# A change to a kernel

A Trainium2 kernel in raw Bass. Each change is traced through the code before it is run; then its result is given, and at the end why.

## The inputs

From the reference program:

~~~python
D_MODEL = 1024
BATCH = 1
SEQ = 512
DEPTH = 2
CTX_LEN = 256
GRID_W = 64
EPS = 1e-6
A_WIDTH = D_MODEL // 4
A_HEADS = 4
A_HEAD_DIM = A_WIDTH // A_HEADS
CHUNK = 128
B_WIDTH = D_MODEL // 2
B_HEADS = 4
B_V_DIM = B_WIDTH // B_HEADS
B_QK_DIM = B_V_DIM // 2
ROPE_AXIS_DIM = B_QK_DIM // 2
ROPE_THETA = 10000.0
Q_BLOCK = 128
C_WIDTH = D_MODEL // 4
C_CONV = 31
MIX_WIDTH = A_WIDTH + B_WIDTH + C_WIDTH
QK_COLS = B_HEADS * 2 * B_QK_DIM
COL_A = 0
COL_Q = COL_A + 2 * A_WIDTH
COL_K = COL_Q + QK_COLS
COL_V = COL_K + QK_COLS
COL_C = COL_V + B_WIDTH
IN_COLS = COL_C + 2 * C_WIDTH
D_FF = ((8 * D_MODEL // 3 + 127) // 128) * 128
FFN_CONV = 3
F32 = jnp.float32
HEAD_DIM = 64
A_HEADS_2 = 8
A_KV_HEADS = 2
A_GROUP = A_HEADS_2 // A_KV_HEADS
B_HEADS_2 = 8
NA_ROWS = 8
NA_COLS = 16
MLA_HEADS = 16
MLA_Q_LORA = 768
MLA_KV_LORA = 256
MLA_NOPE_DIM = 64
MLA_ROPE_DIM = 32
MLA_V_DIM = 64
D_FF_2 = 2816
CONV_WIDTH = 3
N_MOD = 6
DEEPNORM_ALPHA = (2 * DEPTH) ** 0.25
def setup_inputs(seed=0):
    out = dict(first_inputs(seed))
    for name, value in second_inputs(seed + 1).items():
        if name != "x":
            out[name + "_2"] = value
    return out
def setup_inputs(seed=0):
    import zlib
    import numpy as np
    out = dict(_drawn_inputs(seed))
    spreads = {}
    factors = {'ln_v_g': 3.447,
     'ln_v_b': 7.989,
     'b_s': 7.976,
     'q_norm_g': 6.572,
     'k_norm_g': 6.123,
     'subln_g': 2.703,
     'conv_b': 8.0,
     'ln_c_g': 4.355,
     'ln_c_b': 8.0,
     'ffn_conv_b': 5.193,
     'ctx_2': 8.0,
     'c_ctx_2': 4.069,
     'l0_q_gain_2': 8.0,
     'l0_k_gain_2': 8.0,
     'l0_rpb_2': 6.536,
     'l0_ln1_b_2': 2.817,
     'l0_conv_b_2': 8.0,
     'l0_ln2_b_2': 2.819,
     'l1_cq_gain_2': 8.0,
     'l1_ckv_gain_2': 8.0,
     'l1_w_uq_2': 5.805,
     'l1_ln1_b_2': 2.945,
     'l1_conv_b_2': 36.073,
     'l1_ln2_b_2': 2.876}
    for name, (base, spread) in spreads.items():
        noise = np.random.default_rng([zlib.crc32(name.encode()), seed]).standard_normal(out[name].shape)
        drawn = base * np.exp(spread * noise) if base else spread * noise
        out[name] = __import__('jax').numpy.asarray(drawn.astype(out[name].dtype))
    for name, factor in factors.items():
        out[name] = (out[name] * factor).astype(out[name].dtype)
    return out
~~~

## The kernel

This version passes the check below. Parts that the changes do not touch are left out, as marked.

~~~python
import math
from contextlib import ExitStack, contextmanager
import numpy as np
import concourse.bass as bass
from concourse import mybir
ALU = mybir.AluOpType
ACT = mybir.ActivationFunctionType
AX = mybir.AxisListType
F32 = mybir.dt.float32
F32R = mybir.dt.float32r
P = 128
D = 1024
DC = D // P
LAT, CTX = 512, 256
TOK = LAT + CTX
NTC = TOK // P
GRID_W = 64
EPS = 1e-6
FFC = 22
HFF = FFC // 2
# ... lines 21 to 23 left out
CONVW = LAT + PAD + CTX
YPW = CONVW + 2 * PAD
# ... lines 26 to 32 stand in the diff
    c[:, 0:128] = np.eye(P)
# ... lines 34 to 39 stand in the diff
        k, s = (i + 16, -1.0) if i % 32 < 16 else (i - 16, 1.0)
# ... lines 41 to 45 left out
    row, col = (pos // GRID_W).astype(np.float32), (pos % GRID_W).astype(np.float32)
# ... lines 47 to 61 left out
    def __init__(self, name, w, kc, cols, toks, k0=0, m=P, regular=False):
        self.name, self.w, self.kc, self.cols, self.toks, self.k0, self.m = name, w, kc, cols, toks, k0, m
# ... lines 64 to 69 left out
def build(nc, d, out):
# ... lines 71 to 76 left out
    layers = []
    for blk in range(2):
# ... lines 79 to 125 left out
    with ctx:
# ... lines 127 to 129 left out
        def place(name, shape, dt=F32, offset=None):
            nbytes = 4 * int(np.prod(shape[1:]))
            if offset is None:
                offset = at[0]
                at[0] += (nbytes + 31) // 32 * 32
            return nc.alloc_sbuf_tensor_at(name, shape, dt, offset=offset)
        def bank(name):
            return ctx.enter_context(nc.psum_tensor(name, [P, 1024], F32))
        X = place("X", [P, DC, TOK])
# ... lines 139 to 143 left out
        big = lambda c: BIG[:, c * TOK:(c + 1) * TOK]
        MH = place("MH", [P, HFF, TOK], F32R, big0)
        ML = place("ML", [P, HFF, TOK], F32R, big0 + HFF * TOK * 4)
# ... lines 147 to 155 left out
        vt0 = at[0]
# ... lines 157 to 174 stand in the diff
        MROW0 = [place(f"MROW0{i}", [P, 512], F32, vt0 + 8192 + i * 2048) for i in range(2)]
        MODN = place("MODN", [P, 96], F32, pt0 + 11776)
        MWB = [place(f"MWB{i}", [P, DC, 512], F32, big0 + i * 16384) for i in range(4)]
        MASK = place("MASK", [P, 30 * 64], F32, vt0)
        PSTG = [place(f"PSTG{i}", [P, P], F32, pt0 + 10240 + 1024 * i) for i in range(2)]
# ... lines 180 to 216 left out
        PS = [bank(f"PS{i}") for i in range(4)]
        LIN = PS[0:2]
        STAT, AUX = PS[2], PS[3]
        biasd = nc.dram_tensor("bias_rows", (64, 120 * 64), F32, kind="Internal").ap()
        def sem(name):
            return ctx.enter_context(nc.semaphore(name))
        class S:
# ... lines 224 to 232 left out
            bias_filled = sem("bias_filled")
            bias_made = sem("bias_made")
            pe_step = sem("pe_step")
# ... lines 236 to 242 stand in the diff
            c_ready = sem("c_ready")
            mod_done = sem("mod_done")
            sc_clear = sem("sc_clear")
            row0_done = sem("row0_done")
            row0_ready = sem("row0_ready")
            row_ready = sem("row_ready")
            mod_cols = sem("mod_cols")
            mod_copied = sem("mod_copied")
            mod_ready = sem("mod_ready")
            sq_ready = sem("sq_ready")
            sq_used = sem("sq_used")
# ... lines 254 to 294 left out
            lam_in = sem("lam_in")
            lam_done = sem("lam_done")
            lam_exp = sem("lam_exp")
# ... lines 298 to 323 left out
            eps_ready = sem("eps_ready")
# ... lines 325 to 339 left out
            def seen(self, sem, n=1, lag=0):
                self.taken[sem] = self.taken.get(sem, 0) + n
                return max(self.taken[sem] - lag, 0)
            def one(self, sem, at=None):
                if at is None:
                    self.made[sem] = self.made.get(sem, 0) + 1
                    at = self.made[sem]
                self.last = (sem, at)
                return 1
        PARAMS = {}
        for li, L in enumerate(layers):
# ... lines 351 to 377 left out
        def par(li, n, c=0, parts=slice(0, P)):
            part, r = PARAMS[li][0][n]
            return PCOL[parts, part, r + c:r + c + 1]
# ... lines 381 to 384 left out
        def slabs_with(li, half, name, j):
            if name == "w_in":
                return (16 + 2 * (j - 2), 17 + 2 * (j - 2)) if li == 0 and 2 <= j < 18 else ()
            if li == len(layers) - 1:
# ... lines 389 to 395 stand in the diff
# ... lines 396 to 421 left out
        def norm_chunks(name):
# ... lines 423 to 428 stand in the diff
            return e, AUX[:, 384 + 12 * (n % 2):384 + 12 * (n % 2) + e * toks // P], SM[:, 16 + 12 * (n % 2):16 + 12 * (n % 2) + e * toks // P]
        def mod_acc(L, g):
            return AUX[:, 0:256] if L == 0 else AUX[:, 512 * (g % 2):512 * (g % 2) + 256]
        def mod_columns(L, n0, n1):
            return AUX[:, 256 + n0:256 + n1] if L == 0 else STAT[:, n0:n1]
# ... lines 434 to 473 left out
        before = dict(steps=0, rounds=0, act=0, dve=0, halves=0, pool=0, weighed=0)
# ... lines 475 to 601 left out
        def _(sp):
# ... lines 603 to 647 left out
            for j in range(LAT // P):
                sp.wait_ge(S.out_copied, w.seen(S.out_copied))
                sp.dma_start(out[0, j * P:(j + 1) * P, :], BIG[:, j * D:(j + 1) * D]).then_inc(S.out_landed, 16)
            sp.wait_ge(S.out_landed, 16 * (LAT // P))
# ... lines 652 to 658 stand in the diff
                v = src.rearrange("(j p) c -> p j c", p=P)
                pool.dma_start(XSTG[:, j0 * D:(j0 + n) * D].rearrange("p (j c) -> p j c", j=n), v).then_inc(S.x_landed[j0 > 0], 16)
            def load_rows(n):
                if n >= 2:
                    pool.wait_ge(S.par_turned, n - 1)
# ... lines 664 to 705 left out
# ... lines 706 to 723 stand in the diff
                        stage_tokens(d["ctx_2"][0], CTX // P, LAT // P)
                    dn = layers[li - 1]["ffn"][1][1]
                    pool.wait_ge(S.mod_done, 48 * (li + 1))
# ... lines 727 to 733 stand in the diff
# ... lines 734 to 743 left out
# ... lines 744 to 756 stand in the diff
# ... lines 757 to 767 left out
        def _(pe):
# ... lines 769 to 771 left out
            def mm(o, a, b, start, stop):
                return pe.matmul(o, a, b, start=start, stop=stop)
# ... lines 774 to 807 left out
            def linear(x, hi, lo, also=None, ready=None, order=range(DC), mid=None):
                def body(j, t, s):
                    if j < x.lead:
                        if j == 0:
                            lead(x, hi, lo, ready, order)
                    else:
                        tile(t, x.kc, x.toks[j], hi, lo, None, mid and (lambda: mid(j)))
                    if also:
                        also(j)
                tiles(x, body)
            def turn_row(L, g):
                pe.wait_ge(S.row_ready, rows_before(L) + g + 1)
                for i in range(2):
                    n = 2 * g + i
                    last = mm(mod_columns(L, 2 * n, 2 * n + 2), MROW[g % 2][:, i * P:(i + 1) * P], PAIRS, True, True)
                return last
            def mod_with(li, half, name):
                L = slab_layer(li, name)
                def also(j):
                    if L == 2 and slabs_with(li, half, name, j) == (0,):
                        pe.wait_ge(S.c_ready, 2)
                    for m in slabs_with(li, half, name, j):
                        g, first = m // 2, m % 2 == 0
                        pe.wait_ge(S.ms_landed[m % 2], 16 * (ring_index(L, m) // 2 + 1))
                        if L == 0 and first:
                            sums_read()
                            if g > 8:
                                turn_row(L, g - 1)
                        for k in range(4):
                            last = mm(mod_acc(L, g)[32 * k:32 * k + 32, :],
                                      SCP[:, 4 * (m % 2) + k, :], MS[m % 2][:, k, :], first, not first)
                        last.then_inc(S.mod_done, 1)
                        if L == 0 and not first:
                            rows_read[0] = g - 7
                        if L and first and g > 0:
                            turn_row(L, g - 1)
                return also
            summed = [0]
            def sums_read():
                if summed[0]:
                    pe.wait_ge(S.col_std, summed[0])
# ... lines 849 to 854 left out
# ... lines 855 to 860 stand in the diff
# ... lines 861 to 924 left out
            def turn_tokens(j0, n, first):
                pe.wait_ge(S.x_landed[j0 > 0], 16 * first)
                rs_read()
                for j in range(j0, j0 + n):
                    if before := w.seen(S.in_copied, 1, 2):
                        pe.wait_ge(S.in_copied, before)
                    ps = (STAT, AUX)[j % 2]
                    for c in range(DC):
                        last = pe.transpose(ps[:, c * P:(c + 1) * P], XSTG[:, j * D + c * P:j * D + (c + 1) * P], IDENT)
                    last.then_inc(S.in_turned_tile, w.one(S.in_turned_tile))
                pe.wait_ge(S.in_copied, w.taken[S.in_copied])
            def rs_read():
                if w.taken.get(S.rs_free, 0):
                    pe.wait_ge(S.rs_free, w.taken[S.rs_free])
# ... lines 939 to 1000 left out
            def attention(A, L):
# ... lines 1002 to 1087 left out
                for n in range(A.n):
# ... lines 1089 to 1101 left out
                    if not A.mla:
                        for r in rr[2:]:
                            step(r)
                pe.wait_ge(S.exp_done, A.sides_end())
# ... lines 1106 to 1118 stand in the diff
                if li == 0:
# ... lines 1120 to 1143 stand in the diff
                        for k in range(DC):
# ... lines 1145 to 1160 stand in the diff
                    def mid(j):
                        for job in MID.get(j, ()):
# ... lines 1163 to 1212 left out
                norm([range(DC)], T, blk == 1, lambda c: X[:, c, :], True, blk == 0)
                for half in range(2):
# ... lines 1215 to 1224 stand in the diff
            pe.wait_ge(S.final_x, w.seen(S.final_x))
# ... lines 1226 to 1233 left out
        def _(act):
# ... lines 1235 to 1249 left out
            def read_rows(li, half, name, j):
                L = slab_layer(li, name)
                for m in slabs_with(li, half, name, j):
                    if m % 2 == 0:
                        continue
                    g = m // 2
                    act.wait_ge(S.mod_done, 48 * L + m + 1)
                    act.wait_ge(*w.last)
                    act.activation(MROW[g % 2][:, :], mod_acc(L, g), ACT.Copy)\
                        .then_inc(S.row_ready, w.one(S.row_ready))
            def linear(x, evac, early=None):
                def body(j, t, s):
                    if t + 1 < n_tiles and not (x.lead and j == 0):
                        split_next(t)
                    if early:
                        early(j)
                    evac(j, t, x.t0 + s)
                    if j == x.n - 1 and lead_next.get(t + 1):
                        split_next(t + 1)
                tiles(x, body)
            def squares_with(x, T, also=None):
                def evac(j, t, s):
# ... lines 1272 to 1274 left out
                    act.wait_ge(*w.last)
# ... lines 1276 to 1282 stand in the diff
                        act.wait_ge(S.rs_done, before)
                    act.wait_ge(*w.last)
                    act.activation(std, cols, ACT.Sqrt, scale=1.0 / dim, bias=EPSB).then_inc(S.std_ready, w.one(S.std_ready))
                for grp in groups:
# ... lines 1287 to 1291 left out
                    if many(grp):
                        for k, c in enumerate(grp):
                            if center:
                                act.wait_ge(S.centered, w.seen(S.centered))
                            if k > 2:
                                act.wait_ge(S.sq_added, w.taken.get(S.sq_added, 0) + k - 2)
                            act.wait_ge(*w.last)
# ... lines 1299 to 1304 stand in the diff
                    for c in grp:
                        if center:
# ... lines 1307 to 1315 left out
            def make_h(shift=None):
                for c in range(DC):
# ... lines 1318 to 1321 left out
                    else:
                        for n, (a, k) in enumerate(spans(w.toks)):
# ... lines 1324 to 1330 stand in the diff
                act.activation(HH[:, c, 0:toks], src[:, 0:toks], ACT.Copy).then_inc(S.mix_hi, w.one(S.mix_hi))
# ... lines 1332 to 1419 left out
            for li, L in enumerate(layers):
                blk, l, T = L["blk"], L["l"], L["T"]
                if li == 0:
                    act.wait_ge(S.par_copied, 1)
                    act.wait_ge(*w.last)
# ... lines 1425 to 1430 stand in the diff
                    act.wait_ge(*w.last)
                    act.activation(SCP[:, :, 0:2], SC[:, :, 2 * li:2 * li + 2], ACT.Copy).then_inc(S.c_ready, w.one(S.c_ready))
                if l == 0:
                    for j in range(0 if blk == 0 else LAT // P, NTC):
# ... lines 1435 to 1437 left out
                        act.activation(X[:, :, j * P:(j + 1) * P], ps[:, :].rearrange("p (c n) -> p c n", n=P), ACT.Copy)\
# ... lines 1439 to 1459 stand in the diff
# ... lines 1460 to 1611 left out
                for half in range(2):
                    up, dn = L["ffn"][half]
                    def silu_or_hi(j, t, s):
# ... lines 1615 to 1620 left out
                        else:
                            act.wait_ge(S.ffn_mid, w.seen(S.ffn_mid))
                            act.wait_ge(*w.last)
                            act.activation(MH[:, f, 0:T], TMP[1][:, 0:T], ACT.Copy)\
# ... lines 1625 to 1631 stand in the diff
                        linear(dn, row)
# ... lines 1633 to 1636 left out
        def _(dve):
# ... lines 1638 to 1656 left out
            def linear(x, evac, begin=None):
                def body(j, t, s):
                    if begin:
                        begin(j)
                    if t + 1 < n_tiles and not (x.lead and j == 0):
                        split(t + 1, (t + 1) % 2, kc_of[t + 1])
                    evac(j, t, x.t0 + s)
                    if j == x.n - 1 and lead_next.get(t + 1):
                        split(t + 2, t % 2, kc_of[t + 2])
                tiles(x, body)
# ... lines 1667 to 1756 left out
            def attention(A, L):
# ... lines 1758 to 1870 left out
# ... lines 1871 to 1877 stand in the diff
                if summed:
                    dve.wait_ge(*w.last)
                    dve.memset(TMP[0][:, 0:T], 0.0).then_inc(S.dve_step, w.one(S.dve_step))
                def evac(j, t, s):
# ... lines 1882 to 1888 stand in the diff
                        done = S.tile_free if last else S.dve_step
                        dve.scalar_tensor_tensor(out=xc, in0=LIN[s % 2][:, a:a + k], scalar=g, in1=xc, op0=ALU.mult, op1=ALU.add)\
                            .then_inc(done, w.one(done, t + 1 if last else None))
                    if summed:
                        done = S.mean_in if j == DC - 1 else S.dve_step
                        dve.wait_ge(*w.last)
                        dve.tensor_tensor(TMP[0][:, 0:T], TMP[0][:, 0:T], X[:, j, 0:T], ALU.add)\
                            .then_inc(done, w.one(done))
                    if squared:
                        done = S.sq_added if j == DC - 1 else S.dve_step
                        dve.wait_ge(S.sq_part, w.seen(S.sq_part))
# ... lines 1900 to 1975 stand in the diff
# ... lines 1976 to 1978 left out
                if blk == 0:
# ... lines 1980 to 2059 left out
                    def begin(j):
                        if j in (15, 16):
                            gate(j - 15)
                        if j == 18:
                            center("C", S.conv_centered)
                        if j == 19:
# ... lines 2066 to 2072 stand in the diff
                            glu(j - 2)
# ... lines 2074 to 2097 left out
                            scale("C", "cg", S.conv_scaled)
# ... lines 2099 to 2105 stand in the diff
                    dve.wait_ge(*w.last)
                    dve.memset(SM[:, 9:10], 0.0).then_inc(S.sub_in, w.one(S.sub_in))
# ... lines 2108 to 2117 stand in the diff
                        mix_lo(2 + c, big(4 + c), T)
                elif l == 0:
# ... lines 2120 to 2123 left out
                        dve.scalar_tensor_tensor(out=big(c)[:, 0:TOK], in0=big(c)[:, 0:TOK], scalar=par(li, "kg" if c == 4 else "qg"), in1=RS[:, 0:TOK], op0=ALU.mult, op1=ALU.mult)\
# ... lines 2125 to 2170 left out
                if li < 3:
                    dve.wait_ge(*w.last)
                    dve.memset(SM[:, 8:9], 0.0).then_inc(S.rope_free, w.one(S.rope_free))
                if blk == 1:
                    dve.wait_ge(S.alpha_done, w.seen(S.alpha_done, DC))
                residual(L["w_out"], 2, T, blk == 1, blk == 0)
                dve.wait_ge(S.tile_free, L["w_out"].t0 + 8)
# ... lines 2178 to 2188 stand in the diff
                        for c in grp:
                            postnorm_chunk(c, RS, gn, bn)
# ... lines 2191 to 2197 left out
                for half in range(2):
                    up, dn = L["ffn"][half]
                    f0 = half * HFF
                    def gate_or_val(j, t, s):
# ... lines 2202 to 2221 left out
                        else:
# ... lines 2223 to 2227 left out
                            dve.memset(SM[:, 14:15], 0.0).then_inc(S.tile_free, w.one(S.tile_free, t + 1))
                            dve.wait_ge(S.ffn_hi, w.seen(S.ffn_hi))
                            dve.wait_ge(*w.last)
# ... lines 2231 to 2242 stand in the diff
                    norm([range(DC)], T, lambda c: X[:, c, :], D, postnorm("n2g", "n2b"), True)
            dve.wait_ge(*w.last)
            dve.memset(SM[:, 8:9], 0.0).then_inc(S.final_x, w.one(S.final_x))
# ... lines 2246 to 2269 left out
~~~

## The check

Each version is built for the chip and then run in the instruction-level simulator with its race detector on. The run must end, and the outputs must be finite and agree with the reference within bounds. A version can fail by a data race, a semaphore race, a deadlock, NaN or inf, wrong values, a read of memory that it has not written, or a refusal by the build. The simulator fills memory that was never written with NaN and refuses most reads of bytes that still belong to an earlier tile.

## Change 1, to the kernel above

~~~diff
--- before.py
+++ after.py
@@ -26,7 +26,7 @@
 MASKED = -1e30
 MLA_SCALE = 96 ** -0.5
 DEEPNORM_ALPHA = 4 ** 0.25
-CONST_COLS = 128 + 2 + 2
+CONST_COLS = 128 + 2 + 2 + 1
 def shape_constants():
     c = np.zeros((P, CONST_COLS), np.float32)
     rot = np.zeros((2, P, P), np.float32)
@@ -34,6 +34,7 @@
     for g in range(4):
         for v in range(2):
             c[32 * g + v, 130 + v] = 1.0
+    c[:, 132] = 1.0
     for b in range(2):
         c[64 * b:64 * b + 64, 128 + b] = 1.0
     for i in range(P):
@@ -157,18 +158,19 @@
         VT = place("VT", [P, NTC, 512])
         TMP = [place(f"TMP{i}", [P, TOK]) for i in range(3)]
         CST = place("CST", [P, CONST_COLS])
-        ONES = place("ONES", [P, 1])
         PCOL = place("PCOL", [P, 2, P])
-        MOD = place("MOD", [P, 2, 48])
+        MODS = [place(f"MOD{i}", [P, 2, 48]) for i in range(2)]
         MUL = place("MUL", [P, 2, 2, DC])
         SC = place("SC", [P, DC, 4])
         SCP = place("SCP", [P, DC, 32])
-        LAM = place("LAM", [P, 8])
         SM = place("SM", [P, 40])
-        ATT = place("ATT", [P, 48])
+        LAM = SM[:, 0:8]
+        N2 = SC[:, :, :].rearrange("p c n -> p (c n)")[:, 0:16]
+        ATT = place("ATT", [P, 40])
         assert at[0] <= nc.sbuf_usable_end, (at[0], nc.sbuf_usable_end)
         IDENT, BONES = CST[:, 0:128], CST[:, 128:130]
         PAIRS = CST[:, 130:132]
+        ONES = CST[:, 132:133]
         XSTG = nc.alloc_sbuf_tensor_at("XSTG", [P, NTC * D], F32, offset=hh0)
         MS = [place(f"MS{i}", [P, 4, 256], F32, pt0 + i * 4096) for i in range(2)]
         MROW = [place(f"MROW{i}", [P, 256], F32, pt0 + 8192 + i * 1024) for i in range(2)]
@@ -236,7 +238,6 @@
             act_step = sem("act_step")
             dve_step = sem("dve_step")
             pool_step = sem("pool_step")
-            ones_ready = sem("ones_ready")
             in_copied = sem("in_copied")
             par_turned = sem("par_turned")
             par_copied = sem("par_copied")
@@ -389,7 +390,7 @@
                 return ()
             if name == "up":
                 return (24 * half + j,)
-            return (24 * half + 16 + j,) if j >= DC - 2 else ()
+            return (24 * half + 22 + j,) if j < 2 else ()
         def slab_layer(li, name):
             return li if name == "w_in" else li + 1
         def ring_index(L, m):
@@ -423,6 +424,10 @@
             return {"G": (2, 3), "C": (16, 17)}.get(name) or (qk_chunk(name),)
         def norm_toks(name, T):
             return TOK if name[0] == "K" else T
+        def par_bank(n):
+            return (AUX if n < 3 else STAT)[:, 512:1024]
+        def lam_bank(li):
+            return STAT[:, 768:770] if li else AUX[:, 0:2]
         def col_block(li, name, toks):
             e = 1 if name in "GC" else 2
             n = norm_at(li, name)
@@ -652,7 +657,6 @@
         @block.gpsimd
         def _(pool):
             w = Walk(pool)
-            pool.memset(ONES[:], 1.0).then_inc(S.ones_ready, w.one(S.ones_ready))
             pool.memset(SCP[:], 0.0).then_inc(S.sc_clear, w.one(S.sc_clear))
             pool.dma_start(CST[:], d["shape_consts"]).then_inc(S.const_landed, 16)
             def stage_tokens(src, n, j0):
@@ -706,18 +710,27 @@
             stage_tokens(d["x"][0], LAT // P, 0)
             stage_tokens(d["ctx"][0], CTX // P, LAT // P)
             load_rows(1)
-            pool.memset(MASK[:], MASKED).then_inc(S.pool_step, w.one(S.pool_step))
-            pool.wait_ge(*w.last)
-            for half in range(2):
-                pool.dma_start(biasd.rearrange("c (a n) -> (c a) n", a=2)[:, half * 30 * 64:(half + 1) * 30 * 64], MASK[:])\
-                    .then_inc(S.bias_filled, 16)
             load_rows(2)
+            def fill_bias():
+                pool.memset(MASK[:], MASKED).then_inc(S.pool_step, w.one(S.pool_step))
+                pool.wait_ge(*w.last)
+                for half in range(2):
+                    pool.dma_start(biasd.rearrange("c (a n) -> (c a) n", a=2)[:, half * 30 * 64:(half + 1) * 30 * 64], MASK[:])\
+                        .then_inc(S.bias_filled, 16)
+                pool.wait_ge(S.bias_filled, 32)
+                rpb = d["l0_rpb_2"].rearrange("h r c -> (h r) c")
+                flat = biasd.rearrange("c (r k) -> c r k", k=64)
+                for c in range(64):
+                    start = min(max(c - 8, 0), 48)
+                    pool.dma_start(flat[c, :, start:start + 16], rpb[:, start - c + 15:start - c + 31]).then_inc(S.bias_made, 16)
             for li, L in enumerate(layers):
                 blk, l = L["blk"], L["l"]
                 if li:
                     pool.wait_ge(S.rope_free, w.seen(S.rope_free))
                     load_rows(2 * li + 1)
                     load_rows(2 * li + 2)
+                    if li == 1:
+                        fill_bias()
                     if blk == 1 and l == 0:
                         up = layers[li - 1]["ffn"][1][0]
                         pool.wait_ge(S.tile_done, up.t0 + up.n)
@@ -727,7 +740,6 @@
                     pool.wait_ge(S.tile_done, dn.t0 + dn.n)
                 else:
                     pool.wait_ge(S.mod_done, 16)
-                    pool.wait_ge(S.bias_filled, 32)
                 if blk == 0:
                     for n, dst in enumerate((COS0, SIN0)):
                         pool.dma_start(dst[:], d["ropes"][blk, n]).then_inc(S.rope_landed, 16)
@@ -744,13 +756,6 @@
                 else:
                     pool.dma_start(RTB[:], d["ropes"][2].rearrange("n p t -> p n t")).then_inc(S.rope_landed, 16)
                     pool.dma_start(ROTM[:], d["rotations"][1]).then_inc(S.rope_landed, 16)
-                if li == 0:
-                    pool.wait_ge(S.bias_filled, 32)
-                    rpb = d["l0_rpb_2"].rearrange("h r c -> (h r) c")
-                    flat = biasd.rearrange("c (r k) -> c r k", k=64)
-                    for c in range(64):
-                        start = min(max(c - 8, 0), 48)
-                        pool.dma_start(flat[c, :, start:start + 16], rpb[:, start - c + 15:start - c + 31]).then_inc(S.bias_made, 16)
                 if blk == 1 and l == 0:
                     pool.wait_ge(S.bias_made, 16 * 64)
                     pool.wait_ge(S.kv_in, w.seen(S.kv_in))
@@ -855,6 +860,8 @@
             def mixer_job(li, L, job):
                 T = L["T"]
                 kind, _, name = job.partition(" ")
+                if job == "spread K0":
+                    rs_read()
                 if kind == "sum":
                     toks = norm_toks(name, T)
                     e, cols, _ = col_block(li, name, toks)
@@ -1106,13 +1113,15 @@
                 pe.wait_ge(S.pt_ready, A.end["act"])
                 pe.wait_ge(S.pt_dve, A.end["dve"])
             pe.wait_ge(S.const_landed, 16)
-            pe.wait_ge(S.ones_ready, 1)
             def turn_rows(n):
                 rows = ROW_TILES[n][0]
                 pe.wait_ge(S.param_landed[n % 2], rows_landed(n))
                 if n:
                     pe.wait_ge(S.par_copied, n)
-                pe.transpose(AUX[:, 512:512 + rows], PSTG[n % 2][0:rows, :], IDENT[0:rows, 0:rows]).then_inc(S.par_turned, w.one(S.par_turned))
+                pe.transpose(par_bank(n)[:, 0:rows], PSTG[n % 2][0:rows, :], IDENT[0:rows, 0:rows]).then_inc(S.par_turned, w.one(S.par_turned))
+            def lam_sums(o):
+                pe.wait_ge(S.lam_in, w.seen(S.lam_in))
+                mm(o, ONES[0:64, 0:1].to_broadcast([64, P]), LAM[0:64, 0:2], True, True).then_inc(S.lam_done, w.one(S.lam_done))
             turn_rows(0)
             for li, L in enumerate(layers):
                 blk, l, T = L["blk"], L["l"], L["T"]
@@ -1120,24 +1129,13 @@
                     pe.wait_ge(S.par_copied, 1)
                     turn_tokens(0, LAT // P, 1)
                     turn_tokens(LAT // P, CTX // P, 1)
-                    norm([range(DC)], TOK, False, lambda c: X[:, c, :])
-                elif l == 0:
-                    turn_tokens(LAT // P, CTX // P, 2)
-                for part in range(2):
-                    turn_rows(2 * li + 1 + part)
-                if blk == 0:
-                    pe.wait_ge(S.lam_in, w.seen(S.lam_in))
-                    mm(AUX[:, 0:2], ONES[0:64, 0:1].to_broadcast([64, P]), LAM[0:64, 0:2], True, True).then_inc(S.lam_done, w.one(S.lam_done))
-                if li == 0:
                     def turn_rows0(n):
                         pe.wait_ge(S.row0_ready, n + 1)
                         for i in range(4):
                             m = 4 * n + i
                             last = mm(AUX[:, 2 * m:2 * m + 2], MROW0[n % 2][:, i * P:(i + 1) * P], PAIRS, True, True)
                         return last
-                    pe.wait_ge(S.c_ready, 1)
-                    pe.wait_ge(S.lam_exp, 1)
-                    for n in range(4):
+                    def rows0(n):
                         pe.wait_ge(S.mod_landed[n], 16 * DC)
                         if n >= 2:
                             pe.wait_ge(S.row0_ready, n - 1)
@@ -1145,16 +1143,32 @@
                             g = 32 * (k % 4)
                             last = mm(LIN[n % 2][g:g + 32, 0:512], SCP[:, k, :], MWB[n][:, k, :], k < 4, k >= 4)
                         last.then_inc(S.row0_done, w.one(S.row0_done))
-                        if n:
-                            turn_rows0(n - 1)
+                    pe.wait_ge(S.c_ready, 1)
+                    for part in range(2):
+                        rows0(part)
+                    for part in range(2):
+                        turn_rows(1 + part)
+                    turn_rows0(0)
+                    pe.wait_ge(S.par_copied, 3)
+                    norm([range(DC)], TOK, False, lambda c: X[:, c, :])
+                    turn_rows0(1)
+                    for n in range(2, 4):
+                        rows0(n)
+                        if n == 3:
+                            turn_rows0(2)
                     turn_rows0(3).then_inc(S.mod_done, 16)
                     pe.wait_ge(S.mod_ready, w.seen(S.mod_ready))
-                elif blk == 0:
+                    lam_sums(lam_bank(0))
+                elif l == 0:
+                    turn_tokens(LAT // P, CTX // P, 2)
+                if blk == 0 and l:
+                    pe.wait_ge(S.lam_exp, 2)
                     norm([range(DC)], TOK, False, lambda c: X[:, c, :], True, True)
                 if blk == 0:
                     mods = mod_with(li, 0, "w_in")
-                    rs_read()
                     def also(j):
+                        if j == 2:
+                            pe.wait_ge(S.lam_exp, li + 1)
                         mods(j)
                         for job in END.get(j, ()):
                             mixer_job(li, L, job)
@@ -1215,10 +1229,20 @@
                     up, dn = L["ffn"][half]
                     linear(up, HH, HL, mod_with(li, half, "up"), S.h_ready)
                     pe.wait_ge(S.ffn_lo, w.seen(S.ffn_lo, HFF))
-                    linear(dn, MH, ML, mod_with(li, half, "down"))
+                    mods_down = mod_with(li, half, "down")
+                    def next_layer(j):
+                        mods_down(j)
+                        if half and li < 3:
+                            if j == 2:
+                                turn_row(li + 1, 23).then_inc(S.mod_cols, w.one(S.mod_cols))
+                            if j in (3, 4):
+                                turn_rows(2 * li + j)
+                            if j == 6 and li == 0:
+                                lam_sums(lam_bank(1))
+                    linear(dn, MH, ML, next_layer)
                 if li < 3:
-                    turn_row(li + 1, 23).then_inc(S.mod_cols, w.one(S.mod_cols))
                     pe.wait_ge(S.mod_copied, li + 2)
+                    pe.wait_ge(S.par_copied, 2 * li + 5)
                 pe.wait_ge(S.tile_free, L["ffn"][1][1].t0 + 8)
                 if blk == 1:
                     norm([range(DC)], T, True, lambda c: X[:, c, :])
@@ -1276,7 +1300,7 @@
                     act.activation(TMP[(s - x.t0) % 2][:, 0:T], X[:, j, 0:T], ACT.Square)\
                         .then_inc(S.sq_part, w.one(S.sq_part))
                 return evac
-            def norm(groups, toks, chunk, dim, center=False, full=True, summed=False):
+            def norm(groups, toks, chunk, dim, center=False, full=True, summed=False, ahead=None):
                 def root():
                     e, cols, std = norm_cols(w.made.get(S.std_ready, 0), toks, full)
                     if before := w.seen(S.rs_done, 1, 2):
@@ -1299,6 +1323,8 @@
                             act.activation(TMP[k % 2 if k else 2][:, 0:toks], chunk(c)[:, 0:toks], ACT.Square)\
                                 .then_inc(S.sq_part, w.one(S.sq_part))
                         w.seen(S.sq_added, len(grp) - 1)
+                        if ahead:
+                            ahead()
                         act.wait_ge(S.sq_used, w.seen(S.sq_used))
                         root()
                         continue
@@ -1324,7 +1350,7 @@
                             last = act.activation(HH[:, c, a:a + k], TMP[c % 2][:, a:a + k], ACT.Identity, bias=shift(n, c))
                     last.then_inc(S.h_hi, w.one(S.h_hi))
             def shift_of(k):
-                return lambda n, c: MOD[:, n, 24 * k + c:24 * k + c + 1]
+                return lambda n, c: MODS[li % 2][:, n, 24 * k + c:24 * k + c + 1]
             def mix(c, src, toks):
                 act.wait_ge(S.mix_in, w.seen(S.mix_in))
                 act.wait_ge(*w.last)
@@ -1425,6 +1451,15 @@
                     act.activation(SC[:, :, :].rearrange("p c n -> p n c"), PCOL[:, 1, 0:32].rearrange("p (n c) -> p n c", c=DC), ACT.Silu)\
                         .then_inc(S.act_step, w.one(S.act_step))
                     act.wait_ge(S.sc_clear, 1)
+                def lam_exp():
+                    act.wait_ge(S.lam_done, w.seen(S.lam_done))
+                    act.wait_ge(*w.last)
+                    act.activation(LAM[:, 2:4], lam_bank(w.taken[S.lam_done] - 1), ACT.Exp).then_inc(S.lam_exp, w.one(S.lam_exp))
+                def rows0(n):
+                    act.wait_ge(S.row0_done, w.seen(S.row0_done))
+                    act.wait_ge(*w.last)
+                    act.activation(MROW0[n % 2][:, :], LIN[n % 2][:, 0:512], ACT.Copy)\
+                        .then_inc(S.row0_ready, w.one(S.row0_ready))
                 if li < 2:
                     if li == 1:
                         act.wait_ge(S.mod_done, 96)
@@ -1439,21 +1474,18 @@
                             .then_inc(S.in_copied, w.one(S.in_copied))
                     act.wait_ge(*w.last)
                 if li == 0:
-                    norm([range(DC)], TOK, lambda c: X[:, c, :], D)
-                if blk == 0:
-                    act.wait_ge(S.lam_done, w.seen(S.lam_done))
-                    act.wait_ge(*w.last)
-                    act.activation(LAM[:, 2:4], AUX[:, 0:2], ACT.Exp).then_inc(S.lam_exp, w.one(S.lam_exp))
-                if li == 0:
-                    for n in range(4):
-                        act.wait_ge(S.row0_done, w.seen(S.row0_done))
-                        act.wait_ge(*w.last)
-                        act.activation(MROW0[n % 2][:, :], LIN[n % 2][:, 0:512], ACT.Copy)\
-                            .then_inc(S.row0_ready, w.one(S.row0_ready))
+                    def first_rows():
+                        rows0(0)
+                        rows0(1)
+                    norm([range(DC)], TOK, lambda c: X[:, c, :], D, ahead=first_rows)
+                    rows0(2)
+                    rows0(3)
                 if blk == 0 and l:
                     norm([range(DC)], TOK, lambda c: X[:, c, :], D, summed=True)
                 w.toks = TOK
                 make_h(shift_of(0) if blk == 0 else None)
+                if li == 0:
+                    lam_exp()
                 if blk == 0:
                     def square_of(name, source):
                         for k, src in zip(squares_at(li, name), source):
@@ -1625,7 +1657,10 @@
                                 .then_inc(S.ffn_hi, w.one(S.ffn_hi))
                         read_rows(li, half, "up", j)
                     linear(up, silu_or_hi)
-                    row = lambda j, t, s: read_rows(li, half, "down", j)
+                    def row(j, t, s):
+                        read_rows(li, half, "down", j)
+                        if half and li == 0 and j == 7:
+                            lam_exp()
                     if li == 0 and half == 1:
                         linear(dn, squares_with(dn, T, row))
                     else:
@@ -1871,7 +1906,7 @@
                 if not A.mla:
                     read_outs(A.n - 1)
                 w.last = (S.pt_dve, A.end["dve"])
-            def residual(x, which, T, summed=False, squared=False):
+            def residual(x, which, T, summed=False, squared=False, then=None):
                 if squared:
                     dve.wait_ge(*w.last)
                     dve.memset(TMP[2][:, 0:T], 0.0).then_inc(S.dve_step, w.one(S.dve_step))
@@ -1882,7 +1917,7 @@
                     dve.wait_ge(S.tile_done, t + 1)
                     sp = spans(T)
                     for n, (a, k) in enumerate(sp):
-                        g = MOD[:, n, which * 8 + j:which * 8 + j + 1]
+                        g = MODS[li % 2][:, n, which * 8 + j:which * 8 + j + 1]
                         xc = X[:, j, a:a + k]
                         last = n == len(sp) - 1
                         dve.wait_ge(*w.last)
@@ -1900,76 +1935,82 @@
                         dve.wait_ge(*w.last)
                         dve.tensor_tensor(TMP[2][:, 0:T], TMP[2][:, 0:T], TMP[(s - x.t0) % 2][:, 0:T], ALU.add)\
                             .then_inc(done, w.one(done))
+                    if then:
+                        then(j)
                 linear(x, evac)
-            dve.memset(LAM[:], EPS).then_inc(S.eps_ready, w.one(S.eps_ready))
+            dve.memset(LAM, EPS).then_inc(S.eps_ready, w.one(S.eps_ready))
             dve.wait_ge(S.par_turned, w.seen(S.par_turned))
             dve.tensor_copy(PCOL[:, 1, 0:32], AUX[:, 512:544]).then_inc(S.par_copied, w.one(S.par_copied))
             for t in range(2):
                 split(t, t, kc_of[t])
+            def params(li, part):
+                rows = PARAMS[li][1][part][0]
+                dve.wait_ge(S.par_turned, w.seen(S.par_turned))
+                if li == 0 and part:
+                    dve.wait_ge(S.c_ready, 1)
+                dve.wait_ge(*w.last)
+                dve.tensor_copy(PCOL[:, part, 0:rows], par_bank(2 * li + 1 + part)[:, 0:rows]).then_inc(S.par_copied, w.one(S.par_copied))
+            def lam_products(li):
+                for n in range(2):
+                    done = S.lam_in if n else S.dve_step
+                    dve.wait_ge(*w.last)
+                    dve.tensor_tensor(LAM[:, n:n + 1], par(li, ("lq1", "lq2")[n]), par(li, ("lk1", "lk2")[n]), ALU.mult).then_inc(done, w.one(done))
+            def lam_weight(li):
+                dve.wait_ge(S.lam_exp, w.seen(S.lam_exp))
+                dve.wait_ge(*w.last)
+                dve.tensor_tensor(LAM[:, 4:5], LAM[:, 3:4], LAM[:, 2:3], ALU.subtract).then_inc(S.dve_step, w.one(S.dve_step))
+                dve.wait_ge(*w.last)
+                dve.tensor_scalar(LAM[:, 5:6], LAM[:, 4:5], -lam_start(li), None, ALU.add).then_inc(S.dve_step, w.one(S.dve_step))
+            def lam_start(li):
+                return 0.8 - 0.6 * math.exp(-0.3 * layers[li]["l"])
+            def gains(li):
+                if li < 3:
+                    dve.wait_ge(*w.last)
+                    dve.tensor_scalar(par(li, "kg"), par(li, "kg"), 0.125, None, ALU.mult).then_inc(S.dve_step, w.one(S.dve_step))
+                if li < 2:
+                    dve.wait_ge(*w.last)
+                    dve.tensor_scalar(par(li, "sub"), par(li, "sub"), 1.0 - lam_start(li), None, ALU.mult).then_inc(S.dve_step, w.one(S.dve_step))
+            def modulation(li, raw, m0, m1, which, done):
+                part, r = PARAMS[li][0]["b"]
+                MOD = MODS[li % 2]
+                for n in range(2):
+                    dve.wait_ge(*w.last)
+                    dve.tensor_tensor(MOD[:, n, m0:m1], raw.rearrange("p (m v) -> p v m", v=2)[:, n, :], PCOL[:, part, r + m0:r + m1], ALU.add)\
+                        .then_inc(S.dve_step, w.one(S.dve_step))
+                dve.wait_ge(*w.last)
+                for k in which:
+                    for n in range(2):
+                        sc = MOD[:, n, 24 * k + 8:24 * k + 16]
+                        step = done if k == which[-1] and n == 1 else S.dve_step
+                        dve.wait_ge(*w.last)
+                        if li < 2:
+                            pt, r = PARAMS[li][0][("g1", "g2")[k]]
+                            dve.scalar_tensor_tensor(out=MUL[:, k, n, :], in0=sc, scalar=1.0, in1=PCOL[:, pt, r:r + 8], op0=ALU.add, op1=ALU.mult)\
+                                .then_inc(step, w.one(step))
+                        else:
+                            dve.tensor_scalar(MUL[:, k, n, :], sc, 1.0, None, ALU.add).then_inc(step, w.one(step))
+                dve.wait_ge(*w.last)
             for li, L in enumerate(layers):
                 blk, l, T = L["blk"], L["l"], L["T"]
                 if li == 0:
                     sum_squares(range(DC), TOK, lambda c: X[:, c, :], D, False)
+                    for part in range(2):
+                        params(0, part)
+                    lam_products(0)
+                    gains(0)
                     reciprocal(TOK, True)
-                for part, (rows, _) in enumerate(PARAMS[li][1]):
-                    dve.wait_ge(S.par_turned, w.seen(S.par_turned))
-                    if li == 0 and part:
-                        dve.wait_ge(S.c_ready, 1)
-                    dve.wait_ge(*w.last)
-                    dve.tensor_copy(PCOL[:, part, 0:rows], AUX[:, 512:512 + rows]).then_inc(S.par_copied, w.one(S.par_copied))
-                dve.wait_ge(*w.last)
-                if blk == 0:
-                    dve.wait_ge(*w.last)
-                    dve.tensor_tensor(LAM[:, 0:1], par(li, "lq1"), par(li, "lk1"), ALU.mult)\
-                        .then_inc(S.dve_step, w.one(S.dve_step))
-                    dve.wait_ge(*w.last)
-                    dve.tensor_tensor(LAM[:, 1:2], par(li, "lq2"), par(li, "lk2"), ALU.mult)\
-                        .then_inc(S.lam_in, w.one(S.lam_in))
-                    dve.wait_ge(S.lam_exp, w.seen(S.lam_exp))
-                    dve.wait_ge(*w.last)
-                    dve.tensor_tensor(LAM[:, 4:5], LAM[:, 3:4], LAM[:, 2:3], ALU.subtract)\
-                        .then_inc(S.dve_step, w.one(S.dve_step))
-                    dve.wait_ge(*w.last)
-                    lam_init = 0.8 - 0.6 * math.exp(-0.3 * l)
-                    dve.wait_ge(*w.last)
-                    dve.tensor_scalar(LAM[:, 5:6], LAM[:, 4:5], -lam_init, None, ALU.add)\
-                        .then_inc(S.dve_step, w.one(S.dve_step))
-                if l == 0 or blk == 0:
-                    dve.wait_ge(*w.last)
-                    dve.tensor_scalar(par(li, "kg"), par(li, "kg"), 0.125, None, ALU.mult).then_inc(S.dve_step, w.one(S.dve_step))
-                def modulation(raw, m0, m1, which, done):
-                    part, r = PARAMS[li][0]["b"]
-                    for n in range(2):
-                        dve.wait_ge(*w.last)
-                        dve.tensor_tensor(MOD[:, n, m0:m1], raw.rearrange("p (m v) -> p v m", v=2)[:, n, :], PCOL[:, part, r + m0:r + m1], ALU.add)\
-                            .then_inc(S.dve_step, w.one(S.dve_step))
-                    dve.wait_ge(*w.last)
-                    for k in which:
-                        for n in range(2):
-                            sc = MOD[:, n, 24 * k + 8:24 * k + 16]
-                            step = done if k == which[-1] and n == 1 else S.dve_step
-                            dve.wait_ge(*w.last)
-                            if blk == 0:
-                                pt, r = PARAMS[li][0][("g1", "g2")[k]]
-                                dve.scalar_tensor_tensor(out=MUL[:, k, n, :], in0=sc, scalar=1.0, in1=PCOL[:, pt, r:r + 8], op0=ALU.add, op1=ALU.mult)\
-                                    .then_inc(step, w.one(step))
-                            else:
-                                dve.tensor_scalar(MUL[:, k, n, :], sc, 1.0, None, ALU.add).then_inc(step, w.one(step))
-                    dve.wait_ge(*w.last)
-                if li == 0:
                     dve.wait_ge(S.mod_done, 16)
-                    modulation(AUX[:, 0:32], 0, 16, (0,), S.mod_ready)
-                else:
-                    modulation(MODN[:, 0:96], 0, 48, (0, 1), S.mod_ready)
+                    modulation(0, AUX[:, 0:32], 0, 16, (0,), S.mod_ready)
                 def A(k):
                     return lambda n, c: MUL[:, k, n, c:c + 1]
                 def B(k):
-                    return lambda n, c: MOD[:, n, 24 * k + c:24 * k + c + 1]
+                    return lambda n, c: MODS[li % 2][:, n, 24 * k + c:24 * k + c + 1]
                 if li == 0:
                     dve.wait_ge(S.rs_done, w.seen(S.rs_done))
                     make_h(TOK, STAT, 0, A(0), B(0))
                     dve.wait_ge(*w.last)
                     dve.memset(SM[:, 15:16], 0.0).then_inc(S.rs_free, w.one(S.rs_free))
+                    lam_weight(0)
                 elif blk == 0:
                     norm([range(DC)], TOK, lambda c: X[:, c, :], D, lambda grp, RS: make_h(TOK, RS, 0, A(0), B(0)), summed=True)
                 else:
@@ -2066,7 +2107,8 @@
                             inverse("C")
                     def finish(j):
                         if j == 0:
-                            dve.wait_ge(S.bias_filled, 32)
+                            if li == 1:
+                                dve.wait_ge(S.bias_filled, 32)
                             dve.wait_ge(*w.last)
                             dve.memset(YP[:], 0.0).then_inc(S.dve_step, w.one(S.dve_step))
                         if j in (2, 3):
@@ -2099,7 +2141,7 @@
                     linear(L["w_in"], lambda j, t, s: finish(j), begin)
                     if li == 0:
                         dve.wait_ge(S.mod_cols, 1)
-                        modulation(mod_columns(0, 32, 96), 16, 48, (1,), S.mod_copied)
+                        modulation(0, mod_columns(0, 32, 96), 16, 48, (1,), S.mod_copied)
                     for c in (0, 1, 6, 7):
                         mixed_lo(c, big(c if c < 2 else 10 + c))
                     attention(L["attention"], L)
@@ -2108,10 +2150,7 @@
                     def sub(grp, RS):
                         c = grp[0]
                         dve.wait_ge(*w.last)
-                        dve.tensor_tensor(big(c)[:, 0:T], big(c)[:, 0:T], RS[:, 0:T], ALU.mult)\
-                            .then_inc(S.dve_step, w.one(S.dve_step))
-                        dve.wait_ge(*w.last)
-                        dve.tensor_scalar(big(c)[:, 0:T], big(c)[:, 0:T], par(li, "sub"), 1.0 - lam_init, ALU.mult, ALU.mult)\
+                        dve.scalar_tensor_tensor(out=big(c)[:, 0:T], in0=big(c)[:, 0:T], scalar=par(li, "sub"), in1=RS[:, 0:T], op0=ALU.mult, op1=ALU.mult)\
                             .then_inc(S.mix_in, w.one(S.mix_in))
                     norm([(c,) for c in range(4, 8)], T, big, P, sub)
                     for c in range(4):
@@ -2178,11 +2217,12 @@
                 dve.wait_ge(*w.last)
                 dve.memset(SM[:, 8:9], 0.0).then_inc(S.x_done, w.one(S.x_done))
                 def postnorm_chunk(c, RS, gn, bn):
+                    g, b = (N2[:, c:c + 1], N2[:, 8 + c:9 + c]) if gn == "n2g" else (par(li, gn, c), par(li, bn, c))
                     dve.wait_ge(*w.last)
                     dve.tensor_tensor(X[:, c, 0:T], X[:, c, 0:T], RS[:, 0:T], ALU.mult)\
                         .then_inc(S.dve_step, w.one(S.dve_step))
                     dve.wait_ge(*w.last)
-                    dve.tensor_scalar(X[:, c, 0:T], X[:, c, 0:T], par(li, gn, c), par(li, bn, c), ALU.mult, ALU.add)\
+                    dve.tensor_scalar(X[:, c, 0:T], X[:, c, 0:T], g, b, ALU.mult, ALU.add)\
                         .then_inc(S.dve_step, w.one(S.dve_step))
                 def postnorm(gn, bn):
                     def apply(grp, RS):
@@ -2231,12 +2271,33 @@
                             dve.tensor_tensor(ML[:, f, 0:T], TMP[1][:, 0:T], MH[:, f, 0:T].bitcast(F32), ALU.subtract)\
                                 .then_inc(S.ffn_lo, w.one(S.ffn_lo))
                     linear(up, gate_or_val)
-                    residual(dn, 5, T, blk == 1 and half == 1, li == 0 and half == 1)
+                    def next_layer(j):
+                        if li == 3:
+                            return
+                        if j == 3:
+                            dve.wait_ge(S.mod_cols, li + 2)
+                            dve.wait_ge(*w.last)
+                            dve.tensor_copy(MODN[:], STAT[:, 0:96]).then_inc(S.mod_copied, w.one(S.mod_copied))
+                            if blk == 1:
+                                part, r = PARAMS[li][0]["n2g"]
+                                dve.wait_ge(*w.last)
+                                dve.tensor_copy(N2[:], PCOL[:, part, r:r + 16]).then_inc(S.dve_step, w.one(S.dve_step))
+                        if j in (4, 5):
+                            params(li + 1, j - 4)
+                        if j == 5:
+                            if li == 0:
+                                lam_products(1)
+                            gains(li + 1)
+                        if j == 6:
+                            modulation(li + 1, MODN[:, 0:96], 0, 48, (0, 1), S.mod_ready)
+                    if half == 1 and li == 3:
+                        part, r = PARAMS[li][0]["n2g"]
+                        dve.wait_ge(*w.last)
+                        dve.tensor_copy(N2[:], PCOL[:, part, r:r + 16]).then_inc(S.dve_step, w.one(S.dve_step))
+                    residual(dn, 5, T, blk == 1 and half == 1, li == 0 and half == 1, next_layer if half else None)
+                if li == 0:
+                    lam_weight(1)
                 dve.wait_ge(S.tile_free, L["ffn"][1][1].t0 + 8)
-                if li < 3:
-                    dve.wait_ge(S.mod_cols, li + 2)
-                    dve.wait_ge(*w.last)
-                    dve.tensor_copy(MODN[:], STAT[:, 0:96]).then_inc(S.mod_copied, w.one(S.mod_copied))
                 if blk == 1:
                     dve.wait_ge(*w.last)
                     dve.memset(SM[:, 8:9], 0.0).then_inc(S.x_done, w.one(S.x_done))
~~~

### Trace

1. Hunks in order.
- CONST_COLS 132→133; column 132 of CST becomes ONES.
- MOD becomes MODS[2]; LAM becomes SM[:, 0:8]; N2 becomes 16 columns of SC; ATT 48→40.
- `ones_ready` and its memset go.
- `slabs_with` for "down" becomes `22 + j` for j < 2.
- New `par_bank`, `lam_bank`.
- Pool: MASK fill and bias DMAs move to `fill_bias` at li == 1.
- PE: `rs_read` moves to "spread K0"; first-layer rows interleave with parameter turns and the norm; next layer's last row, parameter turns and lambda sum move into the down tiles.
- ACT: `ahead` hook, `rows0`, `lam_exp`.
- DVE: parameter, gain, lambda and modulation helpers, called from down tiles; N2 feeds the last postnorm; `bias_filled` wait only at li == 1.

2. ONES. Who writes it? The `shape_consts` DMA, with `c[:, 132] = 1.0`. PE keeps `pe.wait_ge(S.const_landed, 16)` before any use, so the removed wait is covered.

3. Space. CST stays 544 padded bytes (528 and 532 both round there). MODS adds 384; ONES, LAM and ATT give back 32 each. Net +288 bytes. The total cannot be formed, since large placements are left out.

4. Slab indices. Old: 16 + j for j = 6, 7, giving 22, 23. New: j = 0, 1, giving 22, 23. Half 1 gives 46, 47. Up uses 0..21 and 24..45, so ring order is unchanged.

5. First layer, can it deadlock? PE: tokens, `c_ready` 1, `rows0(0)`, `rows0(1)`, `turn_rows(1)`, `turn_rows(2)` (needs `par_copied` 2), `turn_rows0(0)` (needs `row0_ready` 1), `par_copied` 3, norm. DVE: `sum_squares` needs only ACT squares, then `params(0, 0)` on `par_turned` 2, which PE reaches without DVE. ACT: squares, then `ahead` on `row0_done` 1 and 2, both already issued by PE, then `sq_used`. DVE reaches `reciprocal` after both copies. No cycle appears.

6. MROW0 and LIN slots. ACT `rows0(2)` overwrites MROW0[0] after `row0_done` 3. PE issues `rows0(2)` after `turn_rows0(0)`, and the Trainium skill's TensorE page says MATMULs complete in program order, so that read is over. `rows0(3)` needs 4, after `turn_rows0(1)`. PE `rows0(2)` waits `row0_ready` 1 before rewriting LIN[0], and `rows0(3)` waits 2 for LIN[1]. `turn_rows0(2)` waits 3, `turn_rows0(3)` waits 4. All slots are ordered.

7. PSUM banks there. Parameters use AUX 512:1024, the second 2 KiB bank; row columns and the norm sum (AUX 384 up) use the first. Does the norm's start destroy turned columns 0:8? The Trainium skill's PSUM page says `first_mm` clears bits, not data, and each turned column is a single start/stop matmul. The values survive until `modulation(0, AUX[:, 0:32], ...)`. DVE reads parameters from the other bank, and PE waits `par_copied` 3 before the norm.

8. Lambda, layer 0. DVE raises `lam_in` 1 before `reciprocal`. PE writes AUX[:, 0:2] after `mod_ready` 1, once DVE has read the columns. ACT reads it after `make_h`. The next printed writer of that bank is `mod_acc(0)` = AUX[:, 0:256], first at j == 2, behind `pe.wait_ge(S.lam_exp, li + 1)`. MID and END jobs are not printed. DVE's `lam_weight(0)` waits on ACT, which needs only PE's earlier matmul. This closes on printed lines.

9. `rs_read` moved. Could PE overwrite STAT while DVE still reads it as RS? DVE runs `make_h`, then its w_in splits; a later w_in tile needs DVE's split, hence DVE past `make_h`. "spread K0" has the explicit wait. The job table is left out; no printed writer comes earlier, as mod columns in w_in are for L = 0 and lie in AUX.

10. Down tiles, li = 0, half 1. j = 1: slab 47 done, ACT makes row 23. PE j = 2: `turn_row(1, 23)` into STAT[:, 92:96], `mod_cols` 2. PE j = 3: `turn_rows(3)` waits `par_copied` 3, writes STAT second bank, while DVE j == 3 copies STAT[:, 0:96] from the first: no bank conflict. PE j = 4: `turn_rows(4)` waits `par_copied` 4. DVE j = 4 splits tile 5, finishes tile 4 (already issued by PE), and copies on `par_turned` 4: no cycle. DVE j = 5 copies on `par_turned` 5, makes `par_copied` 5 and raises `lam_in` 2. PE j = 6 waits it, so writing STAT[:, 768:770] follows the DVE read. ACT reads at j = 7 on `lam_done` 2; PE waits `lam_exp` 2 before the layer-1 norm. End wait `par_copied` 2·0+5 = 5 matches. At li = 2: `mod_copied` 4, `par_copied` 9 = 1 + 2·4. Matches.

11. Early overwrites. PCOL takes layer li + 1 at j = 4 and 5. Printed later readers of layer li are n2g and n2b, now N2, copied at j == 3 for li = 2 and before the residual for li = 3. The 16-column copy needs n2b right after n2g; the table is left out. N2 overlaps SC, whose last ACT read is at li = 1, ahead of `c_ready` 2 which PE awaits for L = 2. MODS: j = 6 writes MODS[(li+1)%2] while j = 7 still reads MODS[li%2]. MUL is single, but its layer-li readers finished before the up tiles.

12. Parameter staging. For li = 1, `load_rows(3)` waits `par_turned` 2 and `load_rows(4)` waits 3, both met in layer 0. They follow `rope_free`, raised before layer 0's w_out, so they precede the down tiles that use them. PSTG1 ends at pt0 + 11776, exactly where MODN begins.

13. MASK. It spans vt0 .. vt0 + 7680, within VT. At li == 1 Pool has passed `rope_free`, which follows layer 0's attention and sub norm, so PE's VT reads are over. Does the FFN touch it? MH and ML span 67584 bytes from big0, MWB 65536; BIG's size is left out, but the passing code already kept MROW0 at vt0 + 8192 live beside MWB. DVE awaits `bias_filled` 32 before layer 1's YP memset. At layer 0's YP memset no fill is in flight. Pool awaits `bias_filled` 32 before the band DMAs, and `bias_made` 1024 before li = 2 uses them.

14. Arithmetic. `sub` gain is pre-scaled by 1 − lam_start for li 0, 1 and kg by 0.125 for li 0..2, the former sets. The fused sub multiply is the same product. LAM in SM 0:8 avoids printed SM columns 8, 9, 14, 15 and 16..39; other SM uses are not printed.

15. Forecast. No printed line gives a cycle, race or wrong value. The riskiest new access is the lambda sum in STAT's parameter bank, closed by the `lam_in` wait and later by `lam_exp` 2. Residual doubt lies in the hidden aliases of SM, VT and the parameter table. A pass is expected.

Verdict before the run: it passes the check (chance of passing: 80 in 100).

### Result

The version passed the check. It also gave the right result on a Trainium2 chip.

## Why change 1 passed

A near version failed with a data race:

~~~text
PsumBankConflict: PSUM bank conflict (core 0): DVE READ(PS3) and the earlier PE WRITE(PS3) both use PSUM bank 7, partitions 0-31, and nothing orders them: the earlier instruction is PE instruction #77 and engine DVE is only synchronized with PE instructions through #67.
Prior Instruction I-1897 :  PE Matmult out=[dt.float32@PS3_set+901:[[1024, 128], [1, 1]]] in=[dt.float32@CST_70_set+132:[[133, 128], [1, 1]], dt.float32@TMP2_69_set+640:[[768, 128], [1, 128]]] start_tensor_calc=True stop_tensor_calc=True tile_size=(128, 128) tile_position=(0, 0)  update:S[sq_used]++1
[cut]
~~~

From that version to this one:

~~~diff
--- before.py
+++ after.py
@@ -1150,4 +1150,5 @@
                         turn_rows(1 + part)
                     turn_rows0(0)
+                    pe.wait_ge(S.par_copied, 3)
                     norm([range(DC)], TOK, False, lambda c: X[:, c, :])
                     turn_rows0(1)
~~~

The weakest place is PE's first norm, now issued just after `turn_rows(1 + part)`. Those turns write `par_bank(1)` and `par_bank(2)`, both `AUX[:, 512:1024]`. `AUX` is `PS[3]`, and that half is bank 7 in the message. DVE empties it in `params(0, part)`, after `sum_squares`. Without a wait for those copies, nothing holds the norm's column sums back until they are done.

In the near version PE instruction #77, a matmul with `CST_70_set+132` (the new `ONES`) that updates `sq_used`, writes `PS3_set+901`. Column 901 lies in 512:1024, so it shares bank 7 with the turned parameters. The DVE read was ordered only with PE instructions through #67. The message does not print the DVE instruction, but counting PE's matmuls and transposes identifies it. One first turn, 48 token transposes, 16 row matmuls and two parameter turns make #67 `turn_rows(2)`; four matmuls of `turn_rows0(0)` and six norm sums make #77. The DVE read is therefore the `tensor_copy` from `par_bank(2)` in `params(0, 1)`, which waits for that turn.

The two versions differ in one line, `pe.wait_ge(S.par_copied, 3)`. The first `PCOL` copy and the two in `params(0, 0)` and `params(0, 1)` bring the semaphore to 3, so both reads are complete before a norm sum is written. The rule comes from the message, and the PSUM page agrees: two engines on one bank and quadrant must be ordered, even at different columns.

For later layers `par_bank` is in `STAT`, and `pe.wait_ge(S.par_copied, 2 * li + 5)` stands before the next norm.

The trace in hindsight. Step 7 decided it by naming the wait for `par_copied` 3, but with a wrong bank map. It says "row columns and the norm sum (AUX 384 up) use the first". The message puts a norm sum at `PS3_set+901`, bank 7, the parameters' own bank. The 384 offset belongs to `col_block`; the body of `norm_cols` is left out. The wait was thus treated as incidental when it is what prevents the conflict.

Step 5 says of `par_turned` 2 "which PE reaches without DVE". PE first waits for `par_copied` 1, which DVE's first `PCOL` copy raises; there is still no cycle.

Steps 3, 8, 9, 11, 13 and 14 rested partly on left-out lines. The pass settles those doubts for the simulator, and the chip gave the right result.

To carry over. When PSUM evacuations are moved next to another engine's matmuls, find the bank of every matmul output, small statistics columns included, and check for a wait on the last evacuation before the first write to that bank.
